# A change to a kernel

A Trainium2 kernel in raw Bass. Each change is traced through the code before it is run; then its result is given, and at the end why.

## The inputs

From the reference program:

~~~python
D_MODEL = 1024
BATCH = 1
SEQ = 512
DEPTH = 1
CHUNK = 64
HEAD_DIM = 64
N_HEADS_A = 8
N_HEADS_B = 8
WIDTH_A = N_HEADS_A * HEAD_DIM
WIDTH_B = N_HEADS_B * HEAD_DIM
Q_BLOCK = 128
LEFT_CHUNKS = 8
BAND_CHUNKS = LEFT_CHUNKS + 1
BAND = BAND_CHUNKS * CHUNK
REL_CLIP = 128
N_REL = 2 * REL_CLIP + 1
D_FF = 2816
EPS = 1e-6
N_MOD = 9
FORGET_BIAS_CENTER = 3.0
NEG_INF = -1e30
IN_SIZES = (WIDTH_A, WIDTH_A, WIDTH_A, N_HEADS_A, WIDTH_B, WIDTH_B, WIDTH_B, D_MODEL, D_MODEL)
IN_COLS = sum(IN_SIZES)
kernel_name = "hybrid_fox_chunkrel_macaron_block"
_drawn_inputs = setup_inputs
def setup_inputs(seed: int = 0) -> dict:
    key = jax.random.key(seed)
    ks = jax.random.split(key, 24)
    nrm = lambda k, shape, s: jax.random.normal(k, shape, jnp.float32) * s
    L, D = DEPTH, D_MODEL
    return {
        "x": nrm(ks[0], (BATCH, SEQ, D), 1.0),
        "c": nrm(ks[1], (BATCH, D), 1.0),
        "ada_w": nrm(ks[2], (L, D, N_MOD * D), 0.5 * D ** -0.5),
        "ada_b": nrm(ks[3], (L, N_MOD * D), 0.02),
        "norm_ffn1": 1.0 + nrm(ks[4], (L, D), 0.05),
        "ffn1_w_gate": nrm(ks[5], (L, D, D_FF), D ** -0.5),
        "ffn1_w_up": nrm(ks[6], (L, D, D_FF), D ** -0.5),
        "ffn1_w_down": nrm(ks[7], (L, D_FF, D), D_FF ** -0.5),
        "norm_mix": 1.0 + nrm(ks[8], (L, D), 0.05),
        "mix_w_in": nrm(ks[9], (L, D, IN_COLS), D ** -0.5),
        "forget_b": FORGET_BIAS_CENTER + nrm(ks[10], (L, N_HEADS_A), 0.1),
        "branch_gate_b": nrm(ks[11], (L, 2 * D), 0.02),
        "rel_bias": nrm(ks[12], (L, N_HEADS_B, N_REL), 0.5),
        "branch_w_a": nrm(ks[13], (L, WIDTH_A, D), WIDTH_A ** -0.5),
        "branch_w_b": nrm(ks[14], (L, WIDTH_B, D), WIDTH_B ** -0.5),
        "mix_w_out": nrm(ks[15], (L, D, D), D ** -0.5),
        "norm_ffn2": 1.0 + nrm(ks[16], (L, D), 0.05),
        "ffn2_w_gate": nrm(ks[17], (L, D, D_FF), D ** -0.5),
        "ffn2_w_up": nrm(ks[18], (L, D, D_FF), D ** -0.5),
        "ffn2_w_down": nrm(ks[19], (L, D_FF, D), D_FF ** -0.5),
        "final_norm": 1.0 + nrm(ks[20], (D,), 0.05),
    }
def setup_inputs(seed=0):
    import zlib
    import numpy as np
    out = dict(_drawn_inputs(seed))
    spreads = {}
    factors = {'ada_b': 4.029,
     'norm_ffn1': 7.643,
     'norm_mix': 8.0,
     'forget_b': 64.0,
     'branch_gate_b': 50.826,
     'rel_bias': 5.314,
     'norm_ffn2': 7.763}
    for name, (base, spread) in spreads.items():
        noise = np.random.default_rng([zlib.crc32(name.encode()), seed]).standard_normal(out[name].shape)
        drawn = base * np.exp(spread * noise) if base else spread * noise
        out[name] = __import__('jax').numpy.asarray(drawn.astype(out[name].dtype))
    for name, factor in factors.items():
        out[name] = (out[name] * factor).astype(out[name].dtype)
    return out
~~~

## The kernel

This version passes the check below. Parts that the changes do not touch are left out, as marked.

~~~python
from contextlib import ExitStack
import concourse.bass as bass
from concourse import mybir
ALU = mybir.AluOpType
ACT = mybir.ActivationFunctionType
F32 = mybir.dt.float32
F32R = mybir.dt.float32r
BF16 = mybir.dt.bfloat16
ds = bass.ds
P = 128
EPS = 1e-6
NEG_INF = -1e30
BIG = 3.0e38
def hybrid_block(nc, x, c, ada_w, ada_b, norm_ffn1, ffn1_w_gate, ffn1_w_up, ffn1_w_down,
                 norm_mix, mix_w_in, forget_b, branch_gate_b, rel_bias, branch_w_a, branch_w_b,
                 mix_w_out, norm_ffn2, ffn2_w_gate, ffn2_w_up, ffn2_w_down, final_norm, out):
    _, SEQ, D = x.shape
    DT = D // P
    TT = SEQ // P
    FF = ffn1_w_gate.shape[2]
    FT = FF // P
    HA = forget_b.shape[1]
    HB, N_REL = rel_bias.shape[1:]
    DH = 64
    WA, WB = HA * DH, HB * DH
    PAIRS = WA // P
    REL_CLIP = (N_REL - 1) // 2
    SCALE = DH ** -0.5
    N_MOD = ada_b.shape[1] // D
    UT = 8
    FREE = 2
    START = 1
    Y_START = START + 2
    assert SEQ == 512 and DT == 8 and FT == 22 and WA == WB == 512 and REL_CLIP == 128
    PARTS = [(0, 8), (8, 8), (16, 6)]
    U_GU1 = 0
    U_DN1 = U_GU1 + 2 * FT
    U_FA = U_DN1 + 3 * DT
    U_MIX = [U_FA + 1, 0]
    U_BR = [U_MIX[0] + 5 * PAIRS, 0]
    U_MIX[1] = U_BR[0] + DT // 2
    U_BR[1] = U_MIX[1] + 5 * PAIRS
    U_OUT = U_BR[1] + DT // 2
    U_GU2 = U_OUT + DT
    U_DN2 = U_GU2 + 2 * FT
    U_END = U_DN2 + 3 * DT
    OFF_A = (0, WA, 2 * WA)
    OFF_F = 3 * WA
    OFF_B = (3 * WA + HA, 3 * WA + HA + WB, 3 * WA + HA + 2 * WB)
    OFF_G = 3 * WA + HA + 3 * WB
    QKV_OFF = (OFF_A, OFF_B)
    T_ORDER = (3, 2, 0, 1)
    T_OFF = {3: 0, 2: 512, 0: 896, 1: 1024}
    J_PIECES = ((0,), (1, 3, 2))
    PIECE_COLS = (slice(0, 512), slice(512, 1280))
    J_OFF = {0: 0, 1: 512, 3: 896, 2: 1024}
    CW = 1280
    C_N1, C_NM, C_N2, C_AB, C_GB = 0, DT, 2 * DT, 3 * DT, 3 * DT + N_MOD * DT
    C_NF = C_GB + 2 * DT
    N_PRM = C_NF + DT
    M_SH = (0, 3 * DT, 6 * DT)
    M_SC = (DT, 4 * DT, 7 * DT)
    M_G = (2 * DT, 5 * DT, 8 * DT)
    ADA0, ADA1, ADA2 = 4, FT // 2, DT // 2
    AC, AC2 = 512, 384
    ROWS_V = (5, 5, 6, 6)
    N_LAST = ADA2 * AC2 // P
    assert (ADA0 + ADA1) * AC + ADA2 * AC2 == N_MOD * D
    ctx = ExitStack()
    with ctx:
        def sb(name, shape, dt=F32, stack=ctx):
            return stack.enter_context(nc.sbuf_tensor(name, shape, dt))
        def sem(name):
            return ctx.enter_context(nc.semaphore(name))
# ... lines 75 to 104 left out
            adas = sb("adas", [P, ADA0, DT, AC], stack=at_start)
            adasc = sb("adasc", [P, ADA0, AC], stack=at_start)
        in_ffn = ExitStack()
        with in_ffn:
            actH = sb("actH", [P, FT, SEQ], F32R, stack=in_ffn)
            actL = sb("actL", [P, FT, SEQ], F32R, stack=in_ffn)
            sg = sb("sg", [P, 2, SEQ], stack=in_ffn)
            pr = sb("pr", [P, 2, SEQ], stack=in_ffn)
            adaw = sb("adaw", [P, 2, DT // 2, AC], stack=in_ffn)
            adac = sb("adac", [P, AC], stack=in_ffn)
            adacH = sb("adacH", [P, AC], F32R, stack=in_ffn)
            adacL = sb("adacL", [P, AC], F32R, stack=in_ffn)
            adac2 = sb("adac2", [P, ADA2, AC2], stack=in_ffn)
        in_mix = ExitStack()
        with in_mix:
            gbuf = sb("gbuf", [P, DT, SEQ], stack=in_mix)
            oH = sb("oH", [P, PAIRS, SEQ], F32R, stack=in_mix)
            oL = sb("oL", [P, PAIRS, SEQ], F32R, stack=in_mix)
            ymix = sb("ymix", [P, DT, SEQ], stack=in_mix)
            prob = sb("prob", [P, 2, CW], stack=in_mix)
            ptH = sb("ptH", [P, CW], F32R, stack=in_mix)
            ptL = sb("ptL", [P, CW], F32R, stack=in_mix)
            qHH = sb("qHH", [P, 2, SEQ], F32R, stack=in_mix)
            kHL = sb("kHL", [P, 2, SEQ], F32R, stack=in_mix)
            qL = sb("qL", [P, SEQ], F32R, stack=in_mix)
            vT = sb("vT", [P, SEQ], stack=in_mix)
            vHL = sb("vHL", [P, 2, TT, P], F32R, stack=in_mix)
            osum = sb("osum", [P, SEQ], stack=in_mix)
            bias = sb("bias", [P, 2, SEQ], stack=in_mix)
            negmax = sb("negmax", [P, 2, TT], stack=in_mix)
            spare = sb("spare", [P, 2 * TT], stack=in_mix)
            rowsum = sb("rowsum", [P, 2, TT], stack=in_mix)
            rinv = sb("rinv", [P, 2, TT], stack=in_mix)
            fgate = sb("fgate", [HA, 6, SEQ], stack=in_mix)
            rel = sb("rel", [HB, N_REL], stack=in_mix)
            relx = sb("relx", [HB, SEQ + P], stack=in_mix)
        modrow = tmp[0:1, 0, :]
        modrows = prm_in[0:ADA1 * AC // P, :]
        xg = adaw[:, :, :, :].rearrange("p a b n -> p (a b) n")
        at_end = ExitStack()
        with at_end:
            y = sb("y", [P, TT, D], stack=at_end)
        bank = ctx.enter_context(nc.psum_tensor("bank", [P, 8, SEQ], F32))
        B_ADA, B_BC, B_SSQ, B_FA = 4, 4, 7, 7
        B_LAST = 5
        B_ADA_START = (3, 5, 6, 7)
        Y_BANK = ((0, 1, 2, 3), (4, 5, 6, 0))
        S_BANK = (2, 5)
        mod_d = nc.dram_tensor("mod_d", [1, ADA1 * AC], F32, kind="Internal").ap()
        negF_d = nc.dram_tensor("negF_d", [HA, SEQ], F32, kind="Internal").ap()
        relx_d = nc.dram_tensor("relx_d", [HB, SEQ + P], F32, kind="Internal").ap()
        relb_d = nc.dram_tensor("relb_d", [HB, P, SEQ], F32, kind="Internal").ap()
# ... lines 157 to 159 left out
        unit_done = sem("unit_done")
# ... lines 161 to 190 left out
        ms_done = sem("ms_done")
        pow_done = sem("pow_done")
        newton = sem("newton")
        diag_done = sem("diag_done")
        bc_done = sem("bc_done")
        tmp_done = sem("tmp_done")
        hH_done = sem("hH_done")
        hL_done = sem("hL_done")
        ssq_ps = sem("ssq_ps")
        silu_done = [[sem(f"silu{n}_{j}") for j in range(2)] for n in range(2)]
        prod_done = [[sem(f"prod{n}_{j}") for j in range(2)] for n in range(2)]
        actH_done = [sem(f"actH_done{n}") for n in range(2)]
        actL_done = [sem(f"actL_done{n}") for n in range(2)]
        x_done = [[sem(f"x_done{n}_{j}") for j in range(2)] for n in range(3)]
        sq_done = [sem(f"sq_done{n}") for n in range(3)]
        ssqa_done = [sem(f"ssqa_done{n}") for n in range(3)]
        d_free = [sem(f"d_free{b}") for b in range(2)]
        fa_sem = sem("fa_sem")
        fa_act = sem("fa_act")
        negF_done = sem("negF_done")
        negF_out = sem("negF_out")
        rel_in = sem("rel_in")
        relx_done = sem("relx_done")
        relx_out = sem("relx_out")
        relb_out = sem("relb_out")
        bias_in = sem("bias_in")
        qhi = sem("qhi")
        v_copied = sem("v_copied")
        v_turned = sem("v_turned")
        vhi = sem("vhi")
        s_done = sem("s_done")
        biased = sem("biased")
        exp_done = sem("exp_done")
        rinv_done = sem("rinv_done")
        p_ready = sem("p_ready")
        p_turned = sem("p_turned")
        pthi = sem("pthi")
        pt_ready = sem("pt_ready")
        pv_done = sem("pv_done")
        olo_part = [sem(f"olo_part{h}") for h in range(2)]
        o_summed = [sem(f"o_summed{h}") for h in range(2)]
        ohi = [sem(f"ohi{h}") for h in range(2)]
        o_ready = [sem(f"o_ready{h}") for h in range(2)]
        gates_done = sem("gates_done")
        y_done = sem("y_done")
        yadd_done = sem("yadd_done")
        yhi = sem("yhi")
        yH_ready = sem("yH_ready")
        xg_done = sem("xg_done")
        yt_done = [sem(f"yt_done{e}") for e in range(2)]
        y_ready = [sem(f"y_ready{e}") for e in range(2)]
        out_sent = sem("out_sent")
        def head_rows(h):
            return slice(DH * h, DH * h + DH)
        def turned_v(h):
            return bank[:, 1, :].rearrange("p (a b) -> p a b", a=TT)[:, :, head_rows(h)]
        def f32(ap):
            return ap.bitcast(F32)
        def landed(base, stride, i, k):
            return 16 * ((base + k) // 2 + 1) + i * (8 * stride)
        def tiles_of(w, cols, n=UT, k0=0):
            return w.rearrange("a (k p) n -> p (a k) n", p=P)[:, k0:k0 + n, cols]
        def sp_load(sp, base, stride, i, k, src):
            s = (base + k) % 2
            n, w = src.shape[1], src.shape[2]
            sp.wait_ge(lo_done, base + k - 1 + FREE + i * stride)
            sp.dma_start(raw[s][:, :n * w].rearrange("p (k n) -> p k n", k=n), src).then_inc(raw_in[s], 16)
        def sp_ada(sp, done, i, q, col, width):
            sp.wait_ge(adaw_used[q], done + i + START)
            src = ada_w.rearrange("a (p k) n -> p (a k) n", k=DT)[:, 4 * q:4 * q + 4, ds(col, width)]
            sp.dma_start(adaw[:, q, :, :width], src).then_inc(adaw_in[q], 16)
        def sp_ffn(sp, w_gate, w_up, w_down, u_gu, u_dn, ada):
            def gate_up(i, k0):
                for k in range(k0, 4):
                    w = (w_gate, w_up)[k % 2]
                    sp_load(sp, u_gu, 4, i, k, tiles_of(w, ds(i * 2 * P + (k // 2) * P, P)))
                    if ada and k >= 2:
                        sp_ada(sp, 0, i, k - 2, i * AC + ADA0 * AC, AC)
            if ada:
# ... lines 270 to 272 left out
            with sp.Fori(0, DT // 2) as i:
                for k in range(6):
                    k0, n = PARTS[k % 3]
                    sp_load(sp, u_dn, 6, i, k, tiles_of(w_down, ds(i * 2 * P + (k // 3) * P, P), n, k0))
                    if ada and k < 2:
                        sp_ada(sp, ADA1, i, k, i * AC2 + (ADA0 + ADA1) * AC, AC2)
        def sp_pairs(sp, br):
            offs = QKV_OFF[br]
            with sp.Fori(0, PAIRS // 2) as i:
                for pp in range(2):
                    for k in range(5):
                        if k < 3:
                            cols = ds(i * 2 * P + offs[k] + pp * P, P)
                        else:
                            cols = ds(i * 4 * P + OFF_G + br * D + (2 * pp + k - 3) * P, P)
                        sp_load(sp, U_MIX[br], 10, i, 5 * pp + k, tiles_of(mix_w_in, cols))
        def sp_branch(sp, br):
            w = (branch_w_a, branch_w_b)[br]
            with sp.Fori(0, DT // 4) as i:
                for k in range(2):
                    sp_load(sp, U_BR[br], 2, i, k, tiles_of(w, ds(i * 4 * P + k * 2 * P, 2 * P), 4))
        def load_first_block(eng, b):
            for q in range(2):
                for m in range(2):
                    cols = slice(m * D + b * (AC // 2), m * D + (b + 1) * (AC // 2))
                    eng.dma_start(adas[:, b, 4 * q:4 * q + 4, m * (AC // 2):(m + 1) * (AC // 2)],
                                  ada_w.rearrange("a (p k) n -> p (a k) n", k=DT)[:, 4 * q:4 * q + 4, cols]
                                  ).then_inc(adas_in[b][q], 16)
        block = ctx.enter_context(nc.Block())
        @block.sync
        def _(sp):
# ... lines 304 to 316 left out
            load_first_block(sp, 3)
            sp_ffn(sp, ffn1_w_gate, ffn1_w_up, ffn1_w_down, U_GU1, U_DN1, True)
            sp_load(sp, U_FA, 0, 0, 0, tiles_of(mix_w_in, slice(OFF_F, OFF_F + P)))
            sp_pairs(sp, 0)
# ... lines 321 to 323 left out
            with sp.Fori(0, DT // 2) as i:
                for k in range(2):
                    sp_load(sp, U_OUT, 2, i, k, tiles_of(mix_w_out, ds(i * 2 * P + k * P, P)))
            sp_ffn(sp, ffn2_w_gate, ffn2_w_up, ffn2_w_down, U_GU2, U_DN2, False)
            for t in range(TT):
                for e in range(2):
                    sp.wait_ge(y_ready[e], t + 1)
                    cols = slice(e * SEQ, (e + 1) * SEQ)
                    sp.dma_start(out[0, t * P:(t + 1) * P, cols], y[:, t, cols]).then_inc(out_sent, 16)
            sp.wait_ge(out_sent, 16 * 2 * TT)
        @block.gpsimd
        def _(pool):
            pool.wait_ge(consts_v, 5)
            nc.gpsimd.affine_select(out=ident[:, :], in_=ident[:, :], compare_op=ALU.not_equal, fill=1.0, base=0,
                                    pattern=[[-1, P]], channel_multiplier=1).then_inc(ident_made, 1)
            nc.gpsimd.affine_select(out=mask[0][:, :], in_=mask[0][:, :], compare_op=ALU.is_ge, fill=NEG_INF, base=0,
                                    pattern=[[-1, P]], channel_multiplier=1).then_inc(masks_made, 1)
            def pair_biases(br):
                pool.wait_ge((negF_out, relb_out)[br], 16)
                with pool.Fori(0, PAIRS) as i:
                    pool.wait_ge(biased, i * 8 + 8 * PAIRS * br + START)
                    if br == 0:
                        src = negF_d[ds(i * 2, 2), :].partition_broadcast(P)
                    else:
                        src = relb_d.rearrange("h p s -> p h s")[:, ds(i * 2, 2), :]
                    pool.dma_start(bias[:, :, :], src).then_inc(bias_in, 16)
            for n in range(4):
                pool.wait_ge(ms_done, n + 1)
                nc.gpsimd.tensor_tensor(nrm[:, 1, :], nrm[:, 0, :], mhalf[:, :], ALU.pow).then_inc(pow_done, 1)
                if n == 0:
                    with pool.Fori(0, ADA1) as i:
                        pool.wait_ge(mod_done, i + 1 + START)
                        pool.dma_start(mod_d[:, ds(i * AC, AC)], modrow).then_inc(modrow_out, 16)
                    pool.wait_ge(modrow_out, 16 * ADA1)
                    pool.dma_start(modrows, mod_d.rearrange("a (r n) -> (a r) n", n=P)).then_inc(modrows_in, 16)
                if n == 1:
                    pool.wait_ge(unit_done, U_FA)
                    pool.dma_start(rel[:, :], rel_bias[0, :, :]).then_inc(rel_in, 16)
                    pool.wait_ge(negF_done, 1)
                    pool.dma_start(negF_d, fgate[:, 5, :]).then_inc(negF_out, 16)
                    pair_biases(0)
                    pool.wait_ge(relx_done, 2)
                    pool.dma_start(relx_d, relx[:, :]).then_inc(relx_out, 16)
                    pool.wait_ge(relx_out, 16)
                    pool.dma_start(relb_d, bass.AP(relx_d.tensor, P, [[SEQ + P, HB], [-1, P], [1, SEQ]])).then_inc(relb_out, 16)
                    pair_biases(1)
        @block.scalar
        def _(act):
            def wait_apart(s, v):
                act.wait_ge(s, v)
            def prep(base, stride, i, k, n=UT):
                u = base + k
                if u >= U_END:
                    return
                s = u % 2
                act.wait_ge(raw_in[s], landed(base, stride, i, k))
                if u >= 2:
                    act.wait_ge(unit_done, u - 1 + i * stride)
                nc.scalar.activation(wH[s][:, :n * P], raw[s][:, :n * P], ACT.Copy).then_inc(hi_done, 1)
            def normed(n):
                for d in range(DT):
                    act.wait_ge(tmp_done, n * DT + d + 1)
                    nc.scalar.activation(hH[:, d, :], tmp[:, d % 2, :], ACT.Identity,
                                         bias=mod[:, M_SH[n] + d:M_SH[n] + d + 1]).then_inc(hH_done, 1)
            def gate_up(n, u0, ada):
                with act.Fori(0, FT // 2) as i:
                    for k in range(4):
                        if ada and k == 3:
                            act.wait_ge(ada_step, i * DT + DT)
                            nc.scalar.activation(adacH[:, :], adac[:, :], ACT.Copy).then_inc(ada_hi, 1)
# ... lines 394 to 402 left out
            def squares(m, j, i):
                act.wait_ge(ssqa_done[m], i * 2 + j + START)
                wait_apart(x_done[m][j], i + 1 + START)
                nc.scalar.activation(tmp[:, j:j + 1, :], xT[:, ds(i * 2 + j, 1), :], ACT.Square).then_inc(sq_done[m], 1)
            def down(n, m, u0):
                def body(i):
                    for k in range(6):
                        if not (isinstance(i, int) and n == 1 and k >= 4):
                            prep(u0, 6, i, k + 2, PARTS[(k + 2) % 3][1])
                        if k % 3 == 2:
                            squares(m, k // 3, i)
                            if n == 1:
                                t = ds(i * 2 + k // 3, 1)
                                nc.scalar.activation(xg[:, t, :], xT[:, t, :], ACT.Copy,
                                                     scale=prm[:, ds(i * 2 + (C_NF + k // 3), 1)]).then_inc(xg_done, 1)
# ... lines 418 to 421 left out
            def forget_logs():
                act.wait_ge(fa_act, 2)
                nc.scalar.activation(fgate[:, 2, :], fgate[:, 1, :], ACT.Ln, bias=1.0).then_inc(fa_act, 1)
                act.wait_ge(fa_act, 3)
                nc.scalar.activation(fgate[:, 4, :], fgate[:, 2, :], ACT.Exp, scale=-1.0).then_inc(fa_act, 1)
            def pairs(br):
                u0 = U_MIX[br]
                def body(i, first=False):
                    for pp in range(2):
                        g = i * 2 + (4 * br + pp)
                        k0 = 5 * pp
                        for k, dst, sc in ((0, qHH, SCALE), (1, kHL, 1.0)):
                            prep(u0, 10, i, k0 + k + 2)
                            act.wait_ge(s_done, g * 8 + START)
                            act.wait_ge(unit_done, i * 10 + u0 + k0 + k + 1)
                            for other in range(2 - k):
                                for h in range(2):
                                    nc.scalar.activation(dst[head_rows(h ^ other), h, :], bank[head_rows(h), k, :], ACT.Copy,
                                                         scale=sc).then_inc(qhi, 1)
                            if first and pp == k == 0:
                                forget_logs()
                        act.wait_ge(unit_done, i * 10 + u0 + k0 + 3)
                        nc.scalar.activation(vT[:, :], bank[:, 0, :], ACT.Copy).then_inc(v_copied, 1)
                        prep(u0, 10, i, k0 + 4)
                        for h in range(2):
# ... lines 447 to 452 left out
                            if h == 0:
                                act.wait_ge(v_turned, g + 1)
                                for e in range(2):
                                    nc.scalar.activation(vHL[:, e, :, head_rows(e)], turned_v(e), ACT.Copy).then_inc(vhi, 1)
                        def gate(n):
                            wait_apart(unit_done, i * 10 + u0 + k0 + 4 + n)
                            col = i * 4 + C_GB + br * DT + 2 * pp + n
                            nc.scalar.activation(gbuf[:, ds(i * 4 + 2 * pp + n, 1), :], bank[:, n:n + 1, :], ACT.Identity,
                                                 bias=prm[:, ds(col, 1)]).then_inc(d_free[n], 1)
                        def turned_hi(h):
                            act.wait_ge(pv_done, g * 2 + h + START)
                            for n, cols in enumerate(PIECE_COLS):
                                act.wait_ge(p_turned, g * 4 + (2 * h + n + 1))
                                sbk = S_BANK[h]
                                nc.scalar.activation(ptH[:, cols], bank[:, sbk:sbk + 3, :].rearrange("p a b -> p (a b)")[:, cols],
                                                     ACT.Copy).then_inc(pthi, 1)
                        def out_part(h):
                            act.wait_ge(o_ready[h], g + START)
                            act.wait_ge(pv_done, g * 2 + h + 1 + START)
                            nc.scalar.activation(osum[head_rows(h), :], bank[head_rows(1 - h), S_BANK[h], :],
                                                 ACT.Copy).then_inc(olo_part[h], 1)
                        def out_hi(h):
                            wait_apart(o_summed[h], g + 1)
                            nc.scalar.activation(oH[head_rows(h), ds(i * 2 + pp, 1), :],
                                                 osum[head_rows(h), :].rearrange("p (a n) -> p a n", a=1), ACT.Copy).then_inc(ohi[h], 1)
                        turned_hi(0)
                        prep(u0, 10, i, k0 + 5)
# ... lines 480 to 493 left out
            def branch(br):
                act.wait_ge(d_free[0], 1 + 3 * PAIRS * (br + 1))
                act.wait_ge(d_free[1], 5 * PAIRS * (br + 1) + START)
                for d in range(DT):
                    nc.scalar.activation(gbuf[:, d, :], gbuf[:, d, :], ACT.Sigmoid).then_inc(gates_done, 1)
                with act.Fori(0, DT // 4) as i:
                    for k in range(2):
                        prep(U_BR[br], 2, i, k + 2)
                        if br == 1:
                            for e in range(2):
                                t = ds(i * 4 + 2 * k + e, 1)
                                wait_apart(yadd_done, i * 4 + (2 * k + e + 1))
                                nc.scalar.activation(hH[:, t, :], ymix[:, t, :], ACT.Copy).then_inc(yhi, 1)
# ... lines 507 to 550 left out
        def _(dve):
            V = nc.vector
            def wait_apart(s, v, at):
                dve.wait_ge(s, v)
                V.memset(at, 0.0)
            def prep(base, stride, i, k, n=UT):
                u = base + k
                if u >= U_END:
                    return
                s = u % 2
                dve.wait_ge(hi_done, u + 1 + i * stride)
                V.tensor_tensor(wL[s][:, :n * P], raw[s][:, :n * P], f32(wH[s][:, :n * P]), ALU.subtract).then_inc(lo_done, 1)
# ... lines 563 to 577 left out
            def ada_row(i):
                dve.wait_ge(ada_sum, i + 1)
                if not isinstance(i, int):
                    dve.wait_ge(modrow_out, i * 16)
                V.tensor_copy(modrow, bank[0:1, B_ADA, :]).then_inc(mod_done, 1)
# ... lines 583 to 626 left out
            def first_rows(b):
                for k in range(ROWS_V[b]):
                    if k % 4 == 0:
                        dve.wait_ge(adas_in[b][k // 4], 32)
                    if k == 0:
                        ins = V.tensor_scalar(adasc[:, b, :], adas[:, b, 0, :], csilu[:, 0:1], None, ALU.mult)
                    else:
                        dve.wait_ge(adas_step, sum(ROWS_V[:b]) + k)
                        ins = V.scalar_tensor_tensor(out=adasc[:, b, :], in0=adas[:, b, k, :], scalar=csilu[:, k:k + 1],
                                                     in1=adasc[:, b, :], op0=ALU.mult, op1=ALU.add)
                    ins.then_inc(adas_step, 1)
            def first_columns(b):
                def pick(t, c0, stride):
                    return t[:, c0:c0 + 2 * stride].rearrange("p (a d) -> p a d", a=2)
# ... lines 641 to 653 left out
            def scale_columns(n, g_col):
                V.scalar_tensor_tensor(out=gs[:, n, :], in0=mod[:, M_SC[n]:M_SC[n] + DT], scalar=1.0,
                                       in1=prm[:, g_col:g_col + DT], op0=ALU.add, op1=ALU.mult).then_inc(gs_done, 1)
            def gate_up(n, u0, ada):
                def body(i):
                    for k in range(4):
                        j = k // 2
                        if ada and k == 3:
                            dve.wait_ge(ada_hi, i + 1)
                            V.tensor_tensor(adacL[:, :], adac[:, :], f32(adacH[:, :]), ALU.subtract).then_inc(ada_lo, 1)
# ... lines 664 to 669 left out
                        if k % 2:
                            dve.wait_ge(actH_done[n], i * 2 + j + 1)
                            V.tensor_tensor(actL[:, ds(i * 2 + j, 1), :], pr[:, j:j + 1, :], f32(actH[:, ds(i * 2 + j, 1), :]),
                                            ALU.subtract).then_inc(actL_done[n], 1)
                        if ada and k < 3:
                            ada_rows(0, i, (range(4), range(4, 7), range(7, 8))[k], AC,
                                     adac[:, :].rearrange("p (a n) -> p a n", a=1))
                        if ada and k == 3:
                            ada_row(i)
                if ada:
# ... lines 680 to 682 left out
            def residual(m, j, i, b, u):
                dve.wait_ge(unit_done, u)
                V.scalar_tensor_tensor(out=xT[:, ds(i * 2 + j, 1), :], in0=bank[:, b:b + 1, :],
                                       scalar=gres[:, m, ds(i * 2 + j, 1)], in1=xT[:, ds(i * 2 + j, 1), :],
                                       op0=ALU.mult, op1=ALU.add).then_inc(x_done[m][j], 1)
            def add_squares(m, j, i):
                dve.wait_ge(sq_done[m], i * 2 + j + 1)
                dve.wait_ge(ssqa_done[m], i * 2 + j + START)
                V.tensor_tensor(ssqa[:, :], ssqa[:, :], tmp[:, j, :], ALU.add).then_inc(ssqa_done[m], 1)
            def down(n, m, u0, ada):
                def columns():
                    c0, c1 = ADA0 * AC // P, (ADA0 + ADA1) * AC // P
                    dve.wait_ge(ada_sum, ADA1 + 1)
                    V.tensor_tensor(mod[:, c0:c1], bank[:, B_ADA, 0:c1 - c0], prm[:, C_AB + c0:C_AB + c1], ALU.add).then_inc(mod_done, 1)
                    dve.wait_ge(mod_done, ADA1 + 1 + START)
                    V.tensor_scalar(gres[:, 0, :], mod[:, M_G[0]:M_G[0] + DT], 0.5, None, ALU.mult).then_inc(cols_done, 1)
                    scale_columns(1, C_NM)
                    V.tensor_copy(gres[:, 1, :], mod[:, M_G[1]:M_G[1] + DT]).then_inc(cols_done, 1)
                    dve.wait_ge(cols_done, 3)
                def body(i):
                    for k in range(6):
                        if ada and isinstance(i, int) and k == 2:
                            columns()
                        if k % 3 == 2:
                            residual(m, k // 3, i, 5 + k // 3, i * 6 + u0 + k + 1)
                        if not (isinstance(i, int) and n == 1 and k >= 4):
                            prep(u0, 6, i, k + 2, PARTS[(k + 2) % 3][1])
                        if k % 3 == 2:
                            add_squares(m, k // 3, i)
                        if ada and k in (1, 3):
                            ada_rows(ADA1, i, range(4 * (k // 2), 4 * (k // 2) + 4), AC2, adac2[:, ds(i, 1), :])
                if ada:
                    body(0)
                with dve.Fori(int(ada), DT // 2 - n) as i:
                    body(i)
                if n == 1:
                    body(DT // 2 - 1)
            def forget_sums():
                z = fgate
                dve.wait_ge(fa_act, 3)
                dve.wait_ge(d_free[0], 3)
                dve.wait_ge(fa_sem, 3)
                V.tensor_tensor(z[:, 0, :], z[:, 2, :], z[:, 3, :], ALU.add).then_inc(fa_sem, 1)
                dve.wait_ge(fa_act, 4)
                V.tensor_tensor(z[:, 5, :], z[:, 5, :], z[:, 4, :], ALU.mult).then_inc(fa_sem, 1)
                dve.wait_ge(fa_sem, 5)
                V.tensor_tensor(z[:, 0, :], z[:, 0, :], z[:, 5, :], ALU.add).then_inc(fa_sem, 1)
                dve.wait_ge(fa_sem, 6)
                V.tensor_tensor_scan(z[:, 5, :], ones[0:HA, 0:1].to_broadcast([HA, SEQ]), z[:, 0, :], 0.0,
                                     ALU.mult, ALU.add).then_inc(negF_done, 1)
            def pairs(br):
                u0 = U_MIX[br]
                def body(i, first=False):
                    for pp in range(2):
                        g = i * 2 + (4 * br + pp)
                        k0 = 5 * pp
                        prep(u0, 10, i, k0 + 2)
                        for h in range(2):
                            dve.wait_ge(qhi, g * 6 + 4)
                            V.scalar_tensor_tensor(out=qL[head_rows(h), :], in0=bank[head_rows(h), 0, :], scalar=SCALE,
                                                   in1=f32(qHH[head_rows(h), h, :]), op0=ALU.mult, op1=ALU.subtract).then_inc(d_free[0], 1)
                        if first and pp == 0:
                            forget_sums()
                        for h in range(2):
                            dve.wait_ge(qhi, g * 6 + 5 + h)
                            V.tensor_tensor(kHL[head_rows(1 - h), h, :], bank[head_rows(h), 1, :], f32(kHL[head_rows(h), h, :]),
                                            ALU.subtract).then_inc(d_free[1], 1)
                        prep(u0, 10, i, k0 + 3)
                        prep(u0, 10, i, k0 + 4)
                        def biased_scores(h):
                            for n, t in enumerate(T_ORDER):
                                w = P * (t + 1)
                                b0 = (0, SEQ - w)[br]
                                if n == 0:
                                    dve.wait_ge(bias_in, g * 16 + 16)
                                wait_apart(s_done, g * 8 + (h + (1, 5, 5, 7)[n]) + START, spare[:, 4 * h + n:4 * h + n + 1])
                                V.tensor_tensor_reduce(
                                    out=prob[:, h, T_OFF[t]:T_OFF[t] + w],
                                    in0=bank[:, S_BANK[h]:S_BANK[h] + 3, :].rearrange("p a b -> p (a b)")[:, T_OFF[t]:T_OFF[t] + w],
                                    in1=bias[:, h, b0:b0 + w], scale=-1.0, scalar=BIG, op0=ALU.add, op1=ALU.min,
                                    accum_out=negmax[:, h, t:t + 1]).then_inc(biased, 1)
                        def normalised(h):
                            dve.wait_ge(exp_done, g * 8 + (4 * h + 4))
                            V.reciprocal(rinv[:, h, :], rowsum[:, h, :]).then_inc(rinv_done, 1)
                            dve.wait_ge(rinv_done, g * 2 + h + 1)
                            for n, t in enumerate(T_ORDER):
                                a = prob[:, h, T_OFF[t]:T_OFF[t] + P * (t + 1)]
                                V.tensor_scalar(a, a, rinv[:, h, t:t + 1], None, ALU.mult).then_inc(p_ready, 1)
                        def turned_lo(h):
                            for n, cols in enumerate(PIECE_COLS):
                                dve.wait_ge(pthi, g * 4 + (2 * h + n + 1))
                                V.tensor_tensor(ptL[:, cols], bank[:, S_BANK[h]:S_BANK[h] + 3, :].rearrange("p a b -> p (a b)")[:, cols],
                                                f32(ptH[:, cols]), ALU.subtract).then_inc(pt_ready, 1)
                        def out_sum(h):
                            rows = head_rows(h)
                            dve.wait_ge(olo_part[h], g + 1)
                            V.tensor_tensor(osum[rows, :], bank[rows, S_BANK[h], :], osum[rows, :], ALU.add).then_inc(o_summed[h], 1)
                        def out_lo(h):
                            rows = head_rows(h)
                            dve.wait_ge(ohi[h], g + 1)
                            V.tensor_tensor(oL[rows, ds(i * 2 + pp, 1), :], osum[rows, :].rearrange("p (a n) -> p a n", a=1),
                                            f32(oH[rows, ds(i * 2 + pp, 1), :]), ALU.subtract).then_inc(o_ready[h], 1)
                        biased_scores(0)
                        biased_scores(1)
                        normalised(0)
                        dve.wait_ge(vhi, g * 2 + 2)
                        for e in range(2):
                            V.tensor_tensor(vHL[:, e, :, head_rows(1 - e)], turned_v(e), f32(vHL[:, e, :, head_rows(e)]),
                                            ALU.subtract).then_inc(d_free[1], 1)
                        normalised(1)
# ... lines 793 to 800 left out
                if br == 0:
                    body(0, True)
                with dve.Fori(1 - br, PAIRS // 2) as i:
                    body(i)
            def branch(br):
                u0 = U_BR[br]
                with dve.Fori(0, DT // 4) as i:
                    for k in range(2):
                        dve.wait_ge(unit_done, i * 2 + u0 + k + 1)
                        for e in range(2):
                            t = ds(i * 4 + 2 * k + e, 1)
                            dve.wait_ge(gates_done, i * 4 + (DT * br + 2 * k + e + 1))
                            if br == 0:
                                V.tensor_tensor(ymix[:, t, :], bank[:, 2 + 2 * k + e:3 + 2 * k + e, :], gbuf[:, t, :],
                                                ALU.mult).then_inc(y_done, 1)
                            else:
                                V.tensor_tensor(gbuf[:, t, :], bank[:, 2 + 2 * k + e:3 + 2 * k + e, :], gbuf[:, t, :],
                                                ALU.mult).then_inc(y_done, 1)
                        if br == 1:
                            for e in range(2):
                                t = ds(i * 4 + 2 * k + e, 1)
                                dve.wait_ge(y_done, i * 4 + DT + 2 * k + e + 1 + Y_START)
                                V.tensor_tensor(ymix[:, t, :], ymix[:, t, :], gbuf[:, t, :], ALU.add).then_inc(yadd_done, 1)
                        prep(u0, 2, i, k + 2)
                        if br == 1:
                            for e in range(2):
                                t = ds(i * 4 + 2 * k + e, 1)
                                dve.wait_ge(yhi, i * 4 + (2 * k + e + 1))
                                V.tensor_tensor(hL[:, t, :], ymix[:, t, :], f32(hH[:, t, :]), ALU.subtract).then_inc(yH_ready, 1)
            dve.sem_inc(lo_done, FREE)
            for first in (prod_done[0] + prod_done[1] + [mod_done] + x_done[0] + x_done[1] + x_done[2]
                          + actL_done + ssqa_done + [biased, d_free[1]] + o_ready):
                dve.sem_inc(first, START)
            dve.sem_inc(y_done, Y_START)
            V.memset(ident[:, :], 0.0).then_inc(consts_v, 1)
# ... lines 836 to 851 left out
            normed(0)
            gate_up(0, U_GU1, True)
            V.memset(ssqa[:, :], 0.0).then_inc(cols_done, 1)
            down(0, 0, U_DN1, True)
            normed(1)
            dve.wait_ge(ada_sum, ADA1 + 2)
# ... lines 858 to 892 left out
        def _(pe):
            T = nc.tensor
            def three(o, a, b, start, stop):
                T.matmul(o, a[0], b[0], start=start, stop=False)
                T.matmul(o, a[0], b[1], start=False, stop=False)
                return T.matmul(o, a[1], b[0], start=False, stop=stop)
            def tile(s, k):
                return wH[s][:, k * P:(k + 1) * P], wL[s][:, k * P:(k + 1) * P]
            def dense(u, s, o, rhs, ks, first, last, at=0):
                if at == 0:
                    pe.wait_ge(lo_done, u + 1 + FREE)
                for n, k in enumerate(ks):
                    ins = three(o, tile(s, at + n), (rhs[0][:, k, :], rhs[1][:, k, :]), first and n == 0,
                                last and n == len(ks) - 1)
                return ins
            h = (hH, hL)
            a = (actH, actL)
            o_ = (oH, oL)
            def h_unit(u, s, o, ks=range(DT)):
                return dense(u, s, o, h, ks, ks[0] == 0, ks[-1] == DT - 1, ks[0])
            def first_parts(b):
                for q in range(2):
                    pe.wait_ge(adas_in[b][q], 32)
                for n in range(AC // P):
                    for r in range(ROWS_V[b], DT):
                        T.matmul(bank[:, B_ADA_START[b], 4 + n:5 + n], adas[:, b, r, n * P:(n + 1) * P],
                                 csilu[:, r:r + 1], start=r == ROWS_V[b], stop=r == DT - 1)
            def first_sums(b):
                pe.wait_ge(adas_step, sum(ROWS_V[:b + 1]))
                for n in range(AC // P):
                    ins = T.matmul(bank[:, B_ADA_START[b], n:n + 1], adasc[:, b, n * P:(n + 1) * P], ones[:, 0:1],
                                   start=True, stop=True)
                ins.then_inc(adas_sum, 1)
            def two_units(u, banks, ready):
                LAG = 3
                for k in range(DT + LAG):
                    if ready == 0 and k in (2, 4):
                        first_parts(k // 2 + 1)
                        first_sums(k // 2 + 1)
                    for n in range(2):
                        t = k - n * LAG
                        if 0 <= t < DT:
                            if t == 0:
                                pe.wait_ge(lo_done, u + n + 1 + FREE)
                            if n == 0:
                                pe.wait_ge(hL_done, ready + t + 1)
                            ins = three(bank[:, banks[n], :], tile((u + n) % 2, t), (hH[:, t, :], hL[:, t, :]), t == 0, t == DT - 1)
                            if t == DT - 1:
                                ins.then_inc(unit_done, 1)
            def ada_sums(i):
                pe.wait_ge(ada_lo, i + 1)
                pe.wait_ge(mod_done, i + START)
                T.matmul(bank[0:1, B_ADA, :], onesr[:, 0:1], adacH[:, :], start=True, stop=False)
                T.matmul(bank[0:1, B_ADA, :], onesr[:, 0:1], adacL[:, :], start=False, stop=True).then_inc(ada_sum, 1)
            def last_sums(cols):
                pe.wait_ge(ada_step, DT * (ADA1 + ADA2))
                for n in cols:
                    b, e = n // (AC2 // P), n % (AC2 // P)
                    ins = T.matmul(bank[:, B_LAST, n:n + 1], adac2[:, b, e * P:(e + 1) * P], ones[:, 0:1], start=True, stop=True)
                return ins
            def token_squares(m):
                pe.wait_ge(ssqa_done[m], DT + START)
                for t in range(TT):
                    ins = T.matmul(bank[:, B_SSQ, t:t + 1], ssqa[:, t * P:(t + 1) * P], ones[:, 0:1], start=True, stop=True)
                ins.then_inc(ssq_ps, 1)
            def spread(n):
                pe.wait_ge(diag_done, n + 1)
                for t in range(TT):
                    ins = T.matmul(bank[:, B_BC, t * P:(t + 1) * P], ones[:, :], diag[:, t, :], start=True, stop=True)
                ins.then_inc(bc_done, 1)
            def gate_up(n, u0, ready, ada):
                def body(i, k0):
                    for k in range(k0, 4):
                        pe.wait_ge((silu_done, prod_done)[k % 2][n][k // 2], i + START)
                        h_unit(i * 4 + u0 + k, (u0 + k) % 2, bank[:, k, :]).then_inc(unit_done, 1)
                    if ada:
                        ada_sums(i)
                two_units(u0, (0, 1), ready)
                body(0, 2)
                with pe.Fori(1, FT // 2) as i:
                    body(i, 0)
            def down(n, m, u0, ada):
                def body(i):
                    for k in range(6):
# ... lines 977 to 987 left out
                        ins.then_inc(unit_done, 1)
                        if ada and isinstance(i, int) and k == 1:
                            pe.wait_ge(modrows_in, 16)
                            pe.wait_ge(mod_done, ADA1 + START)
# ... lines 992 to 995 left out
                with pe.Fori(int(ada), DT // 2) as i:
                    body(i)
            def pairs(br):
                u0 = U_MIX[br]
                def body(i, q_made=False):
                    for pp in range(2):
                        g = i * 2 + (4 * br + pp)
                        k0 = 5 * pp
                        def unit(k, b, ks=range(DT)):
                            return h_unit(i * 10 + u0 + k0 + k, (u0 + k0 + k) % 2, bank[:, b, :], ks)
                        def flat(hh):
                            return bank[:, S_BANK[hh]:S_BANK[hh] + 3, :].rearrange("p a b -> p (a b)")
                        def scores():
                            for hh in range(2):
                                pe.wait_ge(o_ready[hh], g + START)
                            for t in T_ORDER:
                                w = P * (t + 1)
                                cols = slice(t * P, (t + 1) * P)
                                for hh in range(2):
                                    o = flat(hh)[:, T_OFF[t]:T_OFF[t] + w]
                                    T.matmul(o, qHH[:, hh, cols], kHL[:, hh, :w], start=True, stop=False)
                                    T.matmul(o[:, w - P:], identb[:, :], mask[br][:, :], start=False, stop=False)
                                for hh in range(2):
                                    o = flat(hh)[:, T_OFF[t]:T_OFF[t] + w]
                                    T.matmul(o, qL[head_rows(hh), cols], kHL[head_rows(hh), hh, :w], start=False, stop=True).then_inc(s_done, 1)
                        def turn(hh):
                            pe.wait_ge(p_ready, g * 8 + (4 * hh + 4))
                            for piece in J_PIECES:
                                for j in piece:
                                    for t in range(j, TT):
                                        ins = T.transpose(flat(hh)[:, J_OFF[j] + (t - j) * P:J_OFF[j] + (t - j + 1) * P],
                                                          prob[:, hh, T_OFF[t] + j * P:T_OFF[t] + (j + 1) * P], ident[:, :])
                                ins.then_inc(p_turned, 1)
                        def values(hh):
                            pe.wait_ge(d_free[1], g * 5 + 4 + START)
                            for j in range(TT):
                                if j < 2:
                                    pe.wait_ge(pt_ready, g * 4 + (2 * hh + j + 1))
                                w = SEQ - j * P
                                o = bank[:, S_BANK[hh], j * P:SEQ]
                                pt = slice(J_OFF[j], J_OFF[j] + w)
                                T.matmul(o, vHL[:, hh, j, :], ptH[:, pt], start=j == 0, stop=False)
                                ins = T.matmul(o, vHL[:, hh, j, :], ptL[:, pt], start=False, stop=j == TT - 1)
                            ins.then_inc(pv_done, 1)
                        if not (q_made and pp == 0):
                            pe.wait_ge(d_free[0], g * 3 + 1)
                            unit(0, 0).then_inc(unit_done, 1)
                        pe.wait_ge(d_free[1], g * 5 + START)
                        unit(1, 1).then_inc(unit_done, 1)
# ... lines 1045 to 1062 left out
                if br == 0:
                    body(0, True)
                with pe.Fori(1 - br, PAIRS // 2) as i:
                    body(i)
            def branch(br):
                u0 = U_BR[br]
                for hh in range(2):
                    pe.wait_ge(o_ready[hh], PAIRS * (br + 1) - hh + START)
                with pe.Fori(0, DT // 4) as i:
                    for k in range(2):
                        s = (u0 + k) % 2
                        pe.wait_ge(y_done, i * 4 + (br * DT - 2 + 2 * k) + Y_START)
                        pe.wait_ge(lo_done, i * 2 + u0 + k + 1 + FREE)
                        for q, e in [(q, e) for q in range(PAIRS) for e in range(2)]:
                            if k == e == 0 and q == PAIRS - 1:
                                pe.wait_ge(o_ready[1], PAIRS * (br + 1) + START)
                            cols = slice((q * 2 + e) * P, (q * 2 + e + 1) * P)
                            ins = three(bank[:, 2 + 2 * k + e, :], (wH[s][:, cols], wL[s][:, cols]),
                                        (oH[:, q, :], oL[:, q, :]), q == 0, q == PAIRS - 1)
                        ins.then_inc(unit_done, 1)
            for first in (s_done, pv_done):
                pe.sem_inc(first, START)
            pe.wait_ge(ident_made, 1)
            pe.wait_ge(prm_loaded, 16 * 6)
            T.transpose(bank[:, 0, :N_PRM], prm_in[:N_PRM, :], ident[:N_PRM, :N_PRM]).then_inc(prm_T, 1)
            pe.wait_ge(c_act, 1)
            first_parts(0)
            first_sums(0)
            for t in range(TT):
                pe.wait_ge(x_in[t], 16)
            for d in range(DT):
                if d >= 2:
                    pe.wait_ge(xt_done, d - 1)
                for t in range(TT):
                    ins = T.transpose(bank[:, 1 + d % 2, t * P:(t + 1) * P], xin[:, t, d * P:(d + 1) * P], ident[:, :])
                ins.then_inc(xt_psum, 1)
            first_parts(1)
            spread(0)
            pe.wait_ge(onesr_made, 1)
            first_sums(1)
            gate_up(0, U_GU1, 0, True)
            down(0, 0, U_DN1, True)
            last_sums(range(0, 8))
            token_squares(0)
            last_sums(range(8, N_LAST)).then_inc(ada_sum, 1)
            spread(1)
            two_units(U_FA, (B_FA, 0), DT)
            pe.wait_ge(identb_made, 1)
            pe.wait_ge(masks_made, 2)
            pairs(0)
            branch(0)
            pairs(1)
            branch(1)
            with pe.Fori(0, DT // 2) as i:
                for k in range(2):
                    pe.wait_ge(x_done[1][k], i + START)
                    if k == 0:
                        pe.wait_ge(lo_done, i * 2 + U_OUT + k + 1 + FREE)
                        for q in range(DT):
                            pe.wait_ge(yH_ready, q + 1)
                            ins = three(bank[:, k, :], tile((U_OUT + k) % 2, q), (hH[:, q, :], hL[:, q, :]),
                                        q == 0, q == DT - 1)
                    else:
                        ins = h_unit(i * 2 + U_OUT + k, (U_OUT + k) % 2, bank[:, k, :])
                    ins.then_inc(unit_done, 1)
            token_squares(1)
            spread(2)
            gate_up(1, U_GU2, 2 * DT, False)
            down(1, 2, U_DN2, False)
            def turned_out(e, t):
                for q in range(4):
                    ins = T.transpose(bank[:, Y_BANK[e][t], q * P:(q + 1) * P], xg[:, 4 * e + q, t * P:(t + 1) * P], ident[:, :])
                ins.then_inc(yt_done[e], 1)
            pe.wait_ge(xg_done, 4)
# ... lines 1137 to 1144 left out
_INS = ['x', 'c', 'ada_w', 'ada_b', 'norm_ffn1', 'ffn1_w_gate', 'ffn1_w_up', 'ffn1_w_down', 'norm_mix', 'mix_w_in',
        'forget_b', 'branch_gate_b', 'rel_bias', 'branch_w_a', 'branch_w_b', 'mix_w_out', 'norm_ffn2', 'ffn2_w_gate',
        'ffn2_w_up', 'ffn2_w_down', 'final_norm']
_OUTS = [((1, 512, 1024), 'float32')]
def kernel(**inputs):
# ... lines 1150 to 1152 left out
    from concourse.bass_utils import run_bass_kernel_spmd as _run
    nc = _bacc.Bacc("TRN2", target_bir_lowering=False, num_devices=1)
    arrays, args = {}, []
    for name in _INS:
        a = _np.ascontiguousarray(inputs[name])
        arrays[f"in_{name}_dram"] = a
        args.append(nc.dram_tensor(f"in_{name}_dram", a.shape, _mybir.dt.from_np(a.dtype), kind="ExternalInput").ap())
    for i, (shape, dtype) in enumerate(_OUTS):
        dt = _mybir.dt.from_np(_np.dtype(dtype))
        args.append(nc.dram_tensor(f"out_{i}_dram", shape, dt, kind="ExternalOutput").ap())
# ... lines 1163 to 1166 left out
~~~

## The check

Each version is built for the chip and then run in the instruction-level simulator with its race detector on. The run must end, and the outputs must be finite and agree with the reference within bounds. A version can fail by a data race, a semaphore race, a deadlock, NaN or inf, wrong values, a read of memory that it has not written, or a refusal by the build. The simulator fills memory that was never written with NaN and refuses most reads of bytes that still belong to an earlier tile.

## Change 1, to the kernel above

~~~diff
--- before.py
+++ after.py
@@ -126,7 +126,7 @@
             ptL = sb("ptL", [P, CW], F32R, stack=in_mix)
             qHH = sb("qHH", [P, 2, SEQ], F32R, stack=in_mix)
             kHL = sb("kHL", [P, 2, SEQ], F32R, stack=in_mix)
-            qL = sb("qL", [P, SEQ], F32R, stack=in_mix)
+            qL = sb("qL", [P, 2, SEQ], F32R, stack=in_mix)
             vT = sb("vT", [P, SEQ], stack=in_mix)
             vHL = sb("vHL", [P, 2, TT, P], F32R, stack=in_mix)
             osum = sb("osum", [P, SEQ], stack=in_mix)
@@ -215,6 +215,7 @@
         relb_out = sem("relb_out")
         bias_in = sem("bias_in")
         qhi = sem("qhi")
+        qL_zeroed = sem("qL_zeroed")
         v_copied = sem("v_copied")
         v_turned = sem("v_turned")
         vhi = sem("vhi")
@@ -358,6 +359,7 @@
                     pool.dma_start(modrows, mod_d.rearrange("a (r n) -> (a r) n", n=P)).then_inc(modrows_in, 16)
                 if n == 1:
                     pool.wait_ge(unit_done, U_FA)
+                    nc.gpsimd.memset(f32(qL[:, :, :]), 0.0).then_inc(qL_zeroed, 1)
                     pool.dma_start(rel[:, :], rel_bias[0, :, :]).then_inc(rel_in, 16)
                     pool.wait_ge(negF_done, 1)
                     pool.dma_start(negF_d, fgate[:, 5, :]).then_inc(negF_out, 16)
@@ -737,9 +739,11 @@
                         g = i * 2 + (4 * br + pp)
                         k0 = 5 * pp
                         prep(u0, 10, i, k0 + 2)
+                        if first and pp == 0:
+                            dve.wait_ge(qL_zeroed, 1)
                         for h in range(2):
                             dve.wait_ge(qhi, g * 6 + 4)
-                            V.scalar_tensor_tensor(out=qL[head_rows(h), :], in0=bank[head_rows(h), 0, :], scalar=SCALE,
+                            V.scalar_tensor_tensor(out=qL[head_rows(h), h, :], in0=bank[head_rows(h), 0, :], scalar=SCALE,
                                                    in1=f32(qHH[head_rows(h), h, :]), op0=ALU.mult, op1=ALU.subtract).then_inc(d_free[0], 1)
                         if first and pp == 0:
                             forget_sums()
@@ -1017,7 +1021,7 @@
                                     T.matmul(o[:, w - P:], identb[:, :], mask[br][:, :], start=False, stop=False)
                                 for hh in range(2):
                                     o = flat(hh)[:, T_OFF[t]:T_OFF[t] + w]
-                                    T.matmul(o, qL[head_rows(hh), cols], kHL[head_rows(hh), hh, :w], start=False, stop=True).then_inc(s_done, 1)
+                                    T.matmul(o, qL[:, hh, cols], kHL[:, hh, :w], start=False, stop=True).then_inc(s_done, 1)
                         def turn(hh):
                             pe.wait_ge(p_ready, g * 8 + (4 * hh + 4))
                             for piece in J_PIECES:
@@ -1109,6 +1113,7 @@
             two_units(U_FA, (B_FA, 0), DT)
             pe.wait_ge(identb_made, 1)
             pe.wait_ge(masks_made, 2)
+            pe.wait_ge(qL_zeroed, 1)
             pairs(0)
             branch(0)
             pairs(1)
~~~

### Trace

1. The hunks in order:
 - `qL` becomes `[P, 2, SEQ]` F32R, 2048 to 4096 bytes per partition, so later `in_mix` buffers move up 2048.
 - A new semaphore, `qL_zeroed`.
 - In the GpSimd branch `n == 1`, a memset of all `qL` through `f32(...)` is added after `pool.wait_ge(unit_done, U_FA)`.
 - VectorE waits on it in the first pair and writes `qL[head_rows(h), h, :]`.
 - The score matmul takes `qL[:, hh, cols]` and `kHL[:, hh, :w]`, all 128 rows.
 - PE waits on `qL_zeroed` before `pairs(0)`.

2. Arithmetic. ScalarE writes `dst[head_rows(h ^ other), h, :]`. For `qHH`, `range(2 - k)` has two trips, so both row halves of slot h hold the high part of q. For `kHL` one trip fills `head_rows(h)` with k high, and VectorE fills `head_rows(1 - h)` with k low. The first matmul gives qH·kH + qH·kL. The old second one gave qL·kH over 64 rows; the new one gives that plus zero times kL. Finite kL adds 0, provided the other rows of each slot are zero.

3. Do those rows stay zero? The only later write to `qL` is rows 0–63 of slot 0 and rows 64–127 of slot 1, for g = 0 to 7 across both branches. Rows 64–127 of slot 0 and 0–63 of slot 1 are touched only by the memset, and no overlay is reused between the branches.

4. Layout, taking the stacks to open at one base. `in_mix`: gbuf 0–16384, oH to 24576, oL to 32768, ymix to 49152, prob to 59392, ptH to 64512, ptL to 69632, qHH to 73728, kHL to 77824, `qL` to 81920. Then vT 83968, vHL 88064, osum 90112, bias 94208, four 32-byte tiles to 94336, fgate 106624, rel 107652, relx 110240. `in_ffn`: actH 45056, actL 90112, sg 94208, pr 98304, adaw 114688, with adac2 ending at 126976. The larger stack does not grow.

5. Is the memset early against FFN1? `qL` lies in actL. U_FA = 44 + 24 = 68, and `unit_done` at 68 means all FFN1 units have completed, the last readers of actL. The Trainium skill has MATMULs complete in program order, so earlier reads are finished too.

6. Moved overlays: `rel` now begins 128 bytes into adaw's second half (106496), read by `ada_rows` at k = 3 of the last down trip. In that trip VectorE preps unit 67 before `ada_rows`, so can `unit_done` = 68 arrive while adaw is still read, letting the `rel` DMA overwrite it? By that count alone it can. The GpSimd branch, however, first needs `pool.wait_ge(ms_done, 2)`. PE issues `last_sums(range(0, 8))`, which waits `ada_step` at DT * (11 + 4) = 120, before `token_squares(0)`, whose `ssq_ps` feeds that second mean square. The body of `rstd` is partly left out, but the square sums must pass there. All adaw reads therefore precede the DMA.

7. Other moves: bias now coincides with sg, and negmax and fgate start in pr. FFN1's accesses precede the second norm. On re-entering FFN2, scores, exponentials and output projection have finished; the fgate and relx DMAs were waited through `negF_out` and `relx_out`.

8. Memset against VectorE: `dve.wait_ge(qL_zeroed, 1)` precedes the first `qL` write at pp = 0, i = 0; later writes follow in that queue. PE's wait precedes every read. One increment, threshold 1, no reset.

9. Cycle? Memset needs `ms_done` 2 and unit 67, both made before VectorE or PE reaches its new wait. `negF_done` is awaited only after the memset. PE's `two_units(U_FA, ...)` precedes its wait. No loop closes.

10. Rewrites: at g = 1, VectorE's `qL` write needs `qhi` 10, and ScalarE's increments first wait `s_done` at 8 + START, all eight final score matmuls of g = 0. The same holds at g = 7 with 56 + START. For reads of both halves, `qL` writes precede the `kHL` low writes in VectorE's queue, and `kHL` was already read over 128 rows. The exact PE wait is in left-out lines.

11. Legality: GpSimd writes SBUF only; K = 128, M = 128, w at most 512. Output banks and start/stop flags are unchanged. Zeros written as F32 are exact as F32R; the Trainium skill does not say whether a builder demands an F32R producer.

12. Riskiest is the full-row `qL[:, hh, cols]` read, closed by the memset and both waits; the moved `rel` is closed by `ms_done`. The forecast is a pass, with the F32 view of the memset as residual doubt.

Verdict before the run: it passes the check (chance of passing: 83 in 100).

### Result

The version passed the check. It also gave the right result on a Trainium2 chip.

## Why change 1 passed

A near version failed with a data race:

~~~text
RaceCondition: Serialization hazard (Pool instruction with Q7 core 4 writing SBUF partitions 64-79 then Pool instruction with Q7 core 0 writing SBUF partitions 64-79): the earlier instruction is Pool instruction #21 and engine Pool is only synchronized with Pool instructions through #8 when the current instruction issues; two Q7 cores both reading, or both writing, the same 16 SBUF partitions at the same time can corrupt data and hang the Pool engine (seen on trn2 hardware). Make the Pool engine wait for the earlier instruction's completion before it issues the current one.
Earlier instruction:
[cut]
~~~

From that version to this one:

~~~diff
--- before.py
+++ after.py
@@ -360,6 +360,5 @@
                 if n == 1:
                     pool.wait_ge(unit_done, U_FA)
-                    for h in range(2):
-                        nc.gpsimd.memset(f32(qL[head_rows(1 - h), h, :]), 0.0).then_inc(qL_zeroed, 1)
+                    nc.gpsimd.memset(f32(qL[:, :, :]), 0.0).then_inc(qL_zeroed, 1)
                     pool.dma_start(rel[:, :], rel_bias[0, :, :]).then_inc(rel_in, 16)
                     pool.wait_ge(negF_done, 1)
@@ -741,4 +740,6 @@
                         k0 = 5 * pp
                         prep(u0, 10, i, k0 + 2)
+                        if first and pp == 0:
+                            dve.wait_ge(qL_zeroed, 1)
                         for h in range(2):
                             dve.wait_ge(qhi, g * 6 + 4)
@@ -1113,5 +1114,5 @@
             pe.wait_ge(identb_made, 1)
             pe.wait_ge(masks_made, 2)
-            pe.wait_ge(qL_zeroed, 2)
+            pe.wait_ge(qL_zeroed, 1)
             pairs(0)
             branch(0)
~~~

The easiest place to break is the GpSimd queue itself. The added memset follows the `n == 1` power, `nc.gpsimd.tensor_tensor(nrm[:, 1, :], ...).then_inc(pow_done, 1)`. Between them stands only `pool.wait_ge(unit_done, U_FA)`. A count of 68 means that FFN1's units are done; it says nothing of that power.

The near version zeroed halves. Its first memset, with h = 0, writes rows 64–127, so Q7 core 0, counted from start partition 64, serves partitions 64–79. An earlier whole-height instruction starting at 0 serves them with core 4. That is the message's pair: core 4 writing 64–79, then core 0 writing 64–79. The message prints only #21, with Pool synchronised through #8; likely the power and the first half memset, since `nrm`'s declaration is left out.

`nc.gpsimd.memset(f32(qL[:, :, :]), 0.0)` starts at partition 0 over all 128 rows. Each core then keeps the partitions it served before, so no second core meets them. The rule against two cores on the same 16 partitions comes from the message; the Trainium skill's GPSIMD page adds that consecutive Pool instructions are no barrier between cores.

The full memset also covers rows VectorE fills, so `dve.wait_ge(qL_zeroed, 1)` must order it before those writes. The version without that wait is not run.

The trace in hindsight. The forecast was right. Steps 3, 5 and 8 carried it: the spare rows stay zero, `unit_done` at 68 frees `actL` (`qL` at 77824–81920 lies inside 45056–90112), and both new waits precede their accesses.

The trace did not test the memset against the power before it on GpSimd, the place where the near version failed. Step 11 says only "GpSimd writes SBUF only". It therefore closed the buffer risks but not the core risk.

Step 6 rested on the partly left-out `rstd`, and step 10 left PE's exact wait to unseen lines. The result settles step 11's doubt: the build took the F32 memset of an F32R tile. Step 4's common base is still an assumption.

To carry over. When a change adds a GpSimd compute instruction, compare its start partition with that of earlier GpSimd instructions not yet waited for: if both instructions would read, or both would write, the same 16 partitions with different Q7 cores, a wait for the earlier instruction's completion or an explicit drain is needed on GpSimd between them.
